# First-half input loading, constant DMA queue, and the issue order of the first up-projection weight preparation in a fused HGRN2, windowed-attention and conv-FFN layer

A Trainium2 kernel in Tile, reviewed for correctness before it was run.

## The reference

~~~python
import math
import jax, jax.numpy as jnp
from jax import lax
import numpy as np
D_MODEL = 1024
BATCH = 1
SEQ = 2048
DEPTH = 1
MIX_WIDTH = D_MODEL
HG_HEADS = 4
HG_DK = 128
HG_DV = 128
HG_KEY_WIDTH = HG_HEADS * HG_DK
HG_VAL_WIDTH = HG_HEADS * HG_DV
HG_CHUNK = 64
ATT_HEADS = 8
ATT_KV_HEADS = 2
ATT_GROUP = ATT_HEADS // ATT_KV_HEADS
ATT_HD = 64
ATT_Q_WIDTH = ATT_HEADS * ATT_HD
ATT_KV_WIDTH = ATT_KV_HEADS * ATT_HD
WINDOW = 128
ATT_BLOCK = 128
HG_COLS = 2 * HG_KEY_WIDTH + 2 * HG_VAL_WIDTH
ATT_COLS = ATT_Q_WIDTH + 2 * ATT_KV_WIDTH
IN_COLS = HG_COLS + ATT_COLS
D_FF = 2816
CONV_W = 3
EPS = 1e-6
kernel_name = "hymba_hgrn2_swa_sink_convffn"
def rmsnorm(x, w, eps=EPS):
    xf = x.astype(jnp.float32)
    inv = lax.rsqrt(jnp.mean(xf * xf, axis=-1, keepdims=True) + eps)
    return (xf * inv * w.astype(jnp.float32)).astype(x.dtype)
def hgrn2_chunkwise(q, k, v, log_f):
    B, S, H, DK = q.shape
    DV = v.shape[-1]
    n = S // HG_CHUNK
    def to_chunks(a):
        return a.astype(jnp.float32).reshape(B, n, HG_CHUNK, H, a.shape[-1]).transpose(1, 0, 3, 2, 4)
    qc, kc, vc, gc = to_chunks(q), to_chunks(k), to_chunks(v), to_chunks(log_f)
    causal = jnp.tril(jnp.ones((HG_CHUNK, HG_CHUNK), dtype=bool))[:, :, None]
    def step(state, inp):
        qi, ki, vi, gi = inp
        b = jnp.cumsum(gi, axis=2)
        rel = b[:, :, :, None, :] - b[:, :, None, :, :]
        decay = jnp.exp(jnp.where(causal, rel, -jnp.inf))
        scores = jnp.einsum('bhtk,bhsk,bhtsk->bhts', qi, ki, decay)
        intra = jnp.einsum('bhts,bhsv->bhtv', scores, vi)
        inter = jnp.einsum('bhtk,bhkv->bhtv', qi * jnp.exp(b), state)
        b_last = b[:, :, -1:, :]
        new_state = state * jnp.exp(b_last)[:, :, 0, :, None] + jnp.einsum(
            'bhsk,bhsv->bhkv', ki * jnp.exp(b_last - b), vi)
        return new_state, intra + inter
    state0 = jnp.zeros((B, H, DK, DV), jnp.float32)
    _, out = lax.scan(step, state0, (qc, kc, vc, gc))
    return out.transpose(1, 0, 3, 2, 4).reshape(B, S, H, DV)
def sliding_window_attention_with_sinks(q, k, v, sinks):
    B, S = q.shape[0], q.shape[1]
    nb = S // ATT_BLOCK
    scale = 1.0 / math.sqrt(ATT_HD)
    qb = q.astype(jnp.float32).reshape(B, nb, ATT_BLOCK, ATT_KV_HEADS, ATT_GROUP, ATT_HD)
    def band_keys(a):
        ap = jnp.pad(a.astype(jnp.float32), ((0, 0), (ATT_BLOCK, 0), (0, 0), (0, 0)))
        ap = ap.reshape(B, nb + 1, ATT_BLOCK, ATT_KV_HEADS, ATT_HD)
        return jnp.concatenate([ap[:, :-1], ap[:, 1:]], axis=2)
    kb, vb = band_keys(k), band_keys(v)
    scores = jnp.einsum('bnqhgd,bnkhd->bnhgqk', qb, kb) * scale
    qi = jnp.arange(ATT_BLOCK)[:, None]
    kj = jnp.arange(2 * ATT_BLOCK)[None, :]
    dist = qi + ATT_BLOCK - kj
    band = (dist >= 0) & (dist < WINDOW)
    key_pos = jnp.arange(nb)[:, None] * ATT_BLOCK + jnp.arange(2 * ATT_BLOCK)[None, :] - ATT_BLOCK
    mask = band[None] & (key_pos >= 0)[:, None, :]
    scores = jnp.where(mask[None, :, None, None], scores, -jnp.inf)
    sink = sinks.astype(jnp.float32).reshape(ATT_KV_HEADS, ATT_GROUP)[None, None, :, :, None, None]
    m = jnp.maximum(jnp.max(scores, axis=-1, keepdims=True), sink)
    p = jnp.exp(scores - m)
    denom = jnp.sum(p, axis=-1, keepdims=True) + jnp.exp(sink - m)
    out = jnp.einsum('bnhgqk,bnkhd->bnqhgd', p / denom, vb)
    return out.reshape(B, S, ATT_HEADS * ATT_HD)
def causal_depthwise_conv(a, w, b):
    C = a.shape[-1]
    y = lax.conv_general_dilated(
        a, w[:, None, :].astype(a.dtype), window_strides=(1,), padding=[(CONV_W - 1, 0)],
        dimension_numbers=('NWC', 'WIO', 'NWC'), feature_group_count=C)
    return y + b.astype(a.dtype)
def setup_inputs(seed: int = 0) -> dict:
    key = jax.random.key(seed)
    ks = jax.random.split(key, 16)
    f32 = jnp.float32
    nrm = lambda k, shape, s: jax.random.normal(k, shape, f32) * s
    return {
        "x": jax.random.normal(ks[0], (BATCH, SEQ, D_MODEL), f32),
        "norm_mix_w": 1.0 + nrm(ks[1], (DEPTH, D_MODEL), 0.02),
        "w_in": nrm(ks[2], (DEPTH, D_MODEL, IN_COLS), D_MODEL ** -0.5),
        "b_attn": nrm(ks[3], (DEPTH, ATT_COLS), 0.02),
        "lb_logits": nrm(ks[4], (DEPTH + 1, HG_KEY_WIDTH), 0.1),
        "hg_norm_w": 1.0 + nrm(ks[5], (DEPTH, HG_DV), 0.02),
        "sinks": nrm(ks[6], (DEPTH, ATT_HEADS), 0.5),
        "w_out": nrm(ks[7], (DEPTH, MIX_WIDTH, D_MODEL), MIX_WIDTH ** -0.5),
        "norm_ffn_w": 1.0 + nrm(ks[8], (DEPTH, D_MODEL), 0.02),
        "w_gate": nrm(ks[9], (DEPTH, D_MODEL, D_FF), D_MODEL ** -0.5),
        "w_up": nrm(ks[10], (DEPTH, D_MODEL, D_FF), D_MODEL ** -0.5),
        "conv_w": nrm(ks[11], (DEPTH, CONV_W, D_FF), CONV_W ** -0.5),
        "conv_b": nrm(ks[12], (DEPTH, D_FF), 0.02),
        "w_down": nrm(ks[13], (DEPTH, D_FF, D_MODEL), D_FF ** -0.5),
        "final_norm_w": 1.0 + nrm(ks[14], (D_MODEL,), 0.02),
    }
def reference(x, norm_mix_w, w_in, b_attn, lb_logits, hg_norm_w, sinks, w_out,
              norm_ffn_w, w_gate, w_up, conv_w, conv_b, w_down, final_norm_w):
    B, S, _ = x.shape
    lb_all = jnp.cumsum(jax.nn.softmax(lb_logits.astype(jnp.float32), axis=0), axis=0)[:DEPTH]
    h = x
    for l in range(DEPTH):
        u = rmsnorm(h, norm_mix_w[l])
        proj = u @ w_in[l]
        hq, hf, hi, hg, att = jnp.split(
            proj, [HG_KEY_WIDTH, 2 * HG_KEY_WIDTH, 2 * HG_KEY_WIDTH + HG_VAL_WIDTH, HG_COLS], axis=-1)
        lb = lb_all[l]
        f = lb + (1.0 - lb) * jax.nn.sigmoid(hf.astype(jnp.float32))
        log_f = jnp.log(f).reshape(B, S, HG_HEADS, HG_DK)
        k_hg = (1.0 - f).reshape(B, S, HG_HEADS, HG_DK)
        q_hg = hq.astype(jnp.float32).reshape(B, S, HG_HEADS, HG_DK) * (HG_DK ** -0.5)
        v_hg = hi.reshape(B, S, HG_HEADS, HG_DV)
        o_hg = hgrn2_chunkwise(q_hg, k_hg, v_hg, log_f)
        o_hg = rmsnorm(o_hg, hg_norm_w[l]).reshape(B, S, HG_VAL_WIDTH)
        o_hg = (o_hg * jax.nn.silu(hg.astype(jnp.float32))).astype(h.dtype)
        att = att + b_attn[l]
        aq, ak, av = jnp.split(att, [ATT_Q_WIDTH, ATT_Q_WIDTH + ATT_KV_WIDTH], axis=-1)
        o_att = sliding_window_attention_with_sinks(
            aq.reshape(B, S, ATT_HEADS, ATT_HD),
            ak.reshape(B, S, ATT_KV_HEADS, ATT_HD),
            av.reshape(B, S, ATT_KV_HEADS, ATT_HD),
            sinks[l]).astype(h.dtype)
        mix = jnp.concatenate([o_hg, o_att], axis=-1)
        h = h + mix @ w_out[l]
        v = rmsnorm(h, norm_ffn_w[l])
        gate = causal_depthwise_conv(v @ w_gate[l], conv_w[l], conv_b[l])
        h = h + (jax.nn.silu(gate) * (v @ w_up[l])) @ w_down[l]
    return rmsnorm(h, final_norm_w)
_drawn_inputs = setup_inputs
def setup_inputs(seed=0):
    import zlib
    import numpy as np
    out = dict(_drawn_inputs(seed))
    spreads = {}
    factors = {'norm_mix_w': 2.805,
     'b_attn': 12.252,
     'hg_norm_w': 5.616,
     'sinks': 64.0,
     'norm_ffn_w': 4.266,
     'conv_b': 5.941,
     'final_norm_w': 23.56}
    for name, (base, spread) in spreads.items():
        noise = np.random.default_rng([zlib.crc32(name.encode()), seed]).standard_normal(out[name].shape)
        drawn = base * np.exp(spread * noise) if base else spread * noise
        out[name] = __import__('jax').numpy.asarray(drawn.astype(out[name].dtype))
    for name, factor in factors.items():
        out[name] = (out[name] * factor).astype(out[name].dtype)
    return out
~~~

## The kernel before

This version passed the check below.

Parts that the change does not touch are left out, as marked.

~~~python
import math
from contextlib import ExitStack
import concourse.bass as bass
import concourse.tile as tile
from concourse import mybir
from concourse._compat import with_exitstack
F32 = mybir.dt.float32
F32R = mybir.dt.float32r
U32 = mybir.dt.uint32
I32 = mybir.dt.int32
AF = mybir.ActivationFunctionType
ALU = mybir.AluOpType
AX = mybir.AxisListType
PSUM = bass.MemoryType.PSUM
P = 128
D = 1024
KT = D // P
S = 2048
HALF = 1024
NH = S // HALF
TT = HALF // P
NB = HALF // 512
HG = 4
ATT_J = 4
HD = 64
FF = 2816
FT = FF // P
EPS = 1e-6
PIECES = [2, 2, 2, 2, 2, 1]
OPS = ["B11", "T1", "B21", "T2", "T3", "B22", "T4"]
QUADS = ["A11", "A12", "A21", "A22"]
PRODUCTS = [("P1", "A11", "B11"), ("P5", "S1", "T1"), ("P6", "S2", "T2"), ("P3", "S4", "B22"),
            ("P7", "S3", "T3"), ("P2", "A12", "B21"), ("P4", "A22", "T4")]
AFTER = {2: 'po'}
ORDER = ("f0 q0 l0 qa0 v0 s0 sc0 w0 pv0 p0 f1 q1 l1 g0 pw0 w1 qa1 g1 sc1 f2 s1 q2 p1 qa2 m0 pv1 pw1 l2 v1 "
         "s2 sc2 f3 m5 q3 g2 p2 pv2 pw2 qa3 m6 m1 sc3 l3 m4 m2 s3 g3 pv3 p3 pw3").split()
LEVELS = [1, 2, 4, 8, 16, 32, 64]
NEG = -1.0e30
UT = 7
RAW = 3
VB = 2
@with_exitstack
def hymba_layer(ctx: ExitStack, tc: tile.TileContext, a: dict, out: bass.AP, rows_out: bass.AP):
    nc = tc.nc
    def pool(name, bufs=1, space=None, stack=ctx, **kw):
        if space is not None:
            kw["space"] = space
        return stack.enter_context(tc.tile_pool(name=name, bufs=bufs, **kw))
    cp = pool("const")
    xp = pool("x")
    wp = pool("w")
    hp = pool("h")
    sp = pool("small", bufs=2)
# ... lines 54 to 58 left out
    def ps(kind, name):
        return spaces[kind].tile([P, 512], F32, tag=kind, name=name)
    aux = ("hg", "at")
    def halves():
        return [(b, slice(b * 512, (b + 1) * 512)) for b in range(NB)]
    nmw = cp.tile([P, KT], F32, name="nmw")
    nc.scalar.dma_start(nmw, a["norm_mix_w"])
    ones = cp.tile([P, P], F32, name="ones")
    nc.vector.memset(ones, 1.0)
    warm = cp.tile([P, 1], F32, name="warm")
    nc.scalar.activation(warm, ones[:, 0:1], AF.Sigmoid)
    ident = cp.tile([P, P], F32, name="ident")
    nc.gpsimd.memset(ident, 1.0)
    nc.gpsimd.affine_select(out=ident, in_=ident, compare_op=ALU.is_equal, fill=0.0,
                            base=0, pattern=[[-1, P]], channel_multiplier=1)
    state = cp.tile([P, HG, P], F32, name="state")
    nc.vector.memset(state, 0.0)
    halo = cp.tile([P, FT, 2], F32, name="halo")
    nc.vector.memset(halo, 0.0)
    kc = cp.tile([P, 2, P], F32R, name="kcarry")
    vc = cp.tile([P, P], F32, name="vcarry")
    class C:
        pass
    marks = {}
    def constants():
        C.own = cp.tile([P, P], F32, name="own")
        C.ownT = cp.tile([P, P], F32, name="ownT")
        C.prevT = cp.tile([P, P], F32, name="prevT")
        for t, op, sgn in ((C.own, ALU.is_ge, 1), (C.ownT, ALU.is_ge, -1), (C.prevT, ALU.is_gt, 1)):
            nc.gpsimd.memset(t, 1.0)
            nc.gpsimd.affine_select(out=t, in_=t, compare_op=op, fill=0.0, base=0,
                                    pattern=[[-sgn, P]], channel_multiplier=sgn)
        C.lmask = {}
        for m in LEVELS[:5]:
            t = cp.tile([P, 2, 64], F32, name=f"lmask{m}")
            nb = 64 // m
            nc.gpsimd.memset(t, 1.0)
            for side in range(2):
                ts = t[:, side]
                nc.gpsimd.affine_select(out=ts, in_=ts, compare_op=ALU.is_ge, fill=0.0, base=-side * m,
                                        pattern=[[-2 * m, nb], [0, m]], channel_multiplier=1)
                nc.gpsimd.affine_select(out=ts, in_=ts, compare_op=ALU.is_ge, fill=0.0, base=m - 1 + side * m,
                                        pattern=[[2 * m, nb], [0, m]], channel_multiplier=-1)
            C.lmask[m] = t
        battn = C.battn = cp.tile([P, 6], F32, name="battn")
        nc.scalar.dma_start(battn, a["b_attn"])
        C.bq = cp.tile([P, ATT_J], F32, name="bq")
        nc.vector.tensor_scalar(C.bq, battn[:, 0:ATT_J], 0.125, None, op0=ALU.mult)
        C.hgw = cp.tile([P, 1], F32, name="hgw")
        nc.scalar.dma_start(C.hgw, a["hg_norm_w"])
        C.sinkb = cp.tile([P, ATT_J, 2], F32, name="sinkb")
        nc.scalar.dma_start(C.sinkb.rearrange("p j k -> p (j k)"), a["sinks"].to_broadcast([P, 8]))
        C.nfw = cp.tile([P, KT], F32, name="nfw")
        nc.scalar.dma_start(C.nfw, a["norm_ffn_w"])
        C.fnw = cp.tile([P, KT], F32, name="fnw")
        nc.scalar.dma_start(C.fnw, a["final_norm_w"])
        C.cw = cp.tile([P, FT, 4], F32, name="cw")
        nc.scalar.dma_start(C.cw, a["conv"])
        lbl = cp.tile([P, 2, HG], F32, name="lbl")
        nc.scalar.dma_start(lbl, a["lb_logits"])
        lbm = cp.tile([P, HG], F32, name="lbm")
        nc.vector.tensor_tensor(lbm, lbl[:, 0], lbl[:, 1], op=ALU.max)
        lbe = cp.tile([P, 2, HG], F32, name="lbe")
        nc.vector.tensor_tensor(lbe, lbl, lbm.unsqueeze(1).to_broadcast([P, 2, HG]), op=ALU.subtract)
        nc.scalar.activation(lbe, lbe, AF.Exp)
        nc.vector.tensor_tensor(lbm, lbe[:, 0], lbe[:, 1], op=ALU.add)
        nc.vector.reciprocal(lbm, lbm)
        C.lb = cp.tile([P, HG], F32, name="lb")
        nc.vector.tensor_tensor(C.lb, lbe[:, 0], lbm, op=ALU.mult)
        C.omlb = cp.tile([P, HG], F32, name="omlb")
        nc.vector.tensor_scalar(C.omlb, C.lb, -1.0, 1.0, op0=ALU.mult, op1=ALU.add)
    made = []
    def rsqrt(ss, n, scale, keep=None):
        ms = sp.tile([P, n], F32, tag=f"ms{n}", name="ms")
        nc.vector.tensor_scalar(ms, ss, scale, EPS, op0=ALU.mult, op1=ALU.add)
        y = sp.tile([P, n], F32, tag=f"y{n}{keep}", name="y")
# ... lines 135 to 138 left out
        t = sp.tile([P, n], F32, tag=f"t{n}", name="t")
        for _ in range(3):
            nc.vector.tensor_tensor(t, y, y, op=ALU.mult)
            nc.vector.tensor_tensor(t, t, ms, op=ALU.mult)
            made.append(nc.vector.scalar_tensor_tensor(y, t, 1.5, y, op0=ALU.add, op1=ALU.mult))
        return y
    def raw4(src):
        t = wp.tile([P, D], F32, tag="raw", name="raw", bufs=RAW)
        if src is not None:
            nc.sync.dma_start(t, src)
        return t
    def prep(src, slots=False, parts=(slice(0, D),)):
        raw = raw4(None)
        hi, lo = [hp.tile([P, D], F32R, tag="m", name=f"w{t}", bufs=KT) if slots else
                  wp.tile([P, D], F32R, tag=t, name=f"w{t}", bufs=2) for t in ("hi", "lo")]
        for c in parts:
            nc.sync.dma_start(raw[:, c], src[:, c])
            nc.scalar.copy(hi[:, c], raw[:, c])
            nc.vector.tensor_tensor(lo[:, c], raw[:, c], hi[:, c].bitcast(F32), op=ALU.subtract)
        return hi, lo
    def unit(src, X, name, order=range(KT), kind="mm", then={}, in_turn=False):
        hi, lo = src if isinstance(src, tuple) else prep(src)
        o = [ps(aux[b] if kind == "aux" else kind, f"{name}{b}") for b in range(NB)]
# ... lines 162 to 173 left out
    def new_x():
        return (xp.tile([P, HALF], F32R, tag="xh", name="XH", bufs=KT),
                xp.tile([P, HALF], F32R, tag="xl", name="XL", bufs=KT))
    def split(src, w=None, eng=None, dst=None):
        h, l = dst or new_x()
        if w is None:
            nc.scalar.copy(h, src)
            (eng or nc.vector).tensor_tensor(l, src, h.bitcast(F32), op=ALU.subtract)
        else:
            nc.scalar.activation(h, src, AF.Identity, scale=w)
            nc.vector.scalar_tensor_tensor(l, src, w, h.bitcast(F32), op0=ALU.mult, op1=ALU.subtract)
        return h, l
    class Stats:
        def __init__(self, acc, sq=None, eng=None, k=0):
            self.acc, self.sq, self.eng, self.k = acc, sq, eng or [nc.vector], k
        def halves(self):
            n = self.acc.shape[-1] // 2
            return [Stats(self.acc[:, i * n:(i + 1) * n], self.sq, self.eng, self.k) for i in range(2)]
        def add(self, src):
            t = self.acc if self.k == 0 else self.sq()[:, 0:src.shape[-1]] if self.sq else src
            nc.scalar.activation(t, src, AF.Square)
            if self.k:
                self.eng[self.k % len(self.eng)].tensor_tensor(self.acc, self.acc, t, op=ALU.add)
            self.k += 1
        def inverse(self, keep):
            n = self.acc.shape[-1]
            nt = n // P
            st = ps("hg", "pst")
            for c in range(nt):
                nc.tensor.matmul(st[:, c:c + 1], self.acc[:, c * P:(c + 1) * P], ones[:, 0:1],
                                 start=True, stop=True)
            self.rs = rsqrt(st[:, 0:nt], nt, 1.0 / D, keep)
            return made[-1]
        def spread(self, bank=None):
            n = self.acc.shape[-1]
            w = min(n, 512)
            for b in range(n // w):
                pb = ps(aux[b % 2 if bank is None else bank], "pinv")[:, 0:w]
                for c in range(w // P):
                    i = b * w // P + c
                    nc.tensor.transpose(pb[:, c * P:(c + 1) * P], self.rs[:, i:i + 1].to_broadcast([P, P]), ident)
                if bank is not None:
                    return pb
                nc.scalar.copy(self.acc[:, b * w:(b + 1) * w], pb)
    def inv_tile():
        return xp.tile([P, HALF], F32, tag="inv", name="invb", bufs=1)
    def slot(name):
        return hp.tile([P, HALF], F32, tag="m", name=name, bufs=KT)
    def load(hf, X, stage, W=None):
        st = Stats(inv_tile())
        for kt in range(KT):
            first = W is not None and kt == 0
            if W is not None and kt < 2:
                W.append(prep(a["w_att"][ATT_J + kt], parts=(slice(0, P), slice(P, D)) if first else (slice(0, D),)))
            x = stage()
            X.append(new_x())
            for c in [bs for _, bs in halves()] if first else [slice(0, HALF)]:
                nc.sync.dma_start(x[:, c], a["xP"][kt, :, hf * HALF + c.start:hf * HALF + c.stop])
                split(x[:, c], nmw[:, kt:kt + 1], dst=[t[:, c] for t in X[kt]])
            st.add(x)
            yield st
    def first_unit(X, W, i, then={}):
        return unit(W[i] if W else a["w_att"][ATT_J + i], X, "kv", then=then)
    def blocks(t, turn=False):
        v = t.rearrange("p (g r) -> p g r", r=32)
        return v[:, :, ::-1] if turn else v
    def across(t, base, dims):
        v = t[:, :]
        return bass.AP(v.tensor, v.offset + base, [list(v.ap[0])] + dims)
    def rows(kv):
        return slice(kv * HD, (kv + 1) * HD)
    def att_keys(hf, kv, invb, p):
        KS = p.tile([P, 2, P + HALF], F32R, name="KS")
        V = p.tile([P, 1 + TT, P], F32, name="V")
        if hf:
            nc.vector.tensor_copy(KS[:, :, 0:P], kc)
            nc.vector.tensor_copy(V[:, 0], vc)
        kT, vT = [p.tile([P, HALF], F32, tag="f", name=n, bufs=2) for n in ("kT", "vT")]
        for jj, dst in ((ATT_J, kT), (ATT_J + 1, vT)):
            o = kv[jj - ATT_J]
            for b, bs in halves():
                nc.vector.tensor_tensor(blocks(dst[:, bs], b), blocks(o[b]), blocks(invb[:, bs]), op=ALU.mult)
                nc.scalar.activation(dst[:, bs], dst[:, bs], AF.Identity, bias=C.battn[:, jj:jj + 1])
        for kv in range(2):
            r, other = rows(kv), rows(1 - kv)
            nc.scalar.copy(KS[r, kv, P:], kT[r])
            nc.vector.tensor_tensor(KS[other, kv, P:], kT[r], KS[r, kv, P:].bitcast(F32), op=ALU.subtract)
        for b in range(NB):
            pv = ps("at", "pv")
            for i in range(4):
                t0 = (b * 4 + i) * P
                nc.tensor.transpose(pv[:, i * P:(i + 1) * P], vT[:, t0:t0 + P], ident)
            nc.scalar.copy(V[:, 1 + 4 * b:5 + 4 * b].rearrange("p a b -> p (a b)"), pv)
        if hf + 1 < NH:
            nc.vector.tensor_copy(kc, KS[:, :, HALF:HALF + P])
            nc.vector.tensor_copy(vc, V[:, TT])
        return KS, V
    def attend(hf, j, X, invb, KS, V, mix, p):
        o = unit(a["w_att"][j], X, "q")
        qT = slot(f"att{j}")
        for b, bs in halves():
            nc.vector.scalar_tensor_tensor(blocks(qT[:, bs], b), blocks(o[b]), 0.125, blocks(invb[:, bs]),
# ... lines 276 to 279 left out
        for g in range(NB):
            sc = p.tile([P, 2, 4, P], F32, tag="sc", name="sc", bufs=2)
            gs = slice(g * 512, (g + 1) * 512)
            for kv in range(2):
                r, other = rows(kv), rows(1 - kv)
                qh, ql = [p.tile([P, 512], F32R, tag="pp", name=n, bufs=4) for n in ("qh", "ql")]
# ... lines 286 to 309 left out
            m = p.tile([P, 2, 4], F32, tag="mx", name="m", bufs=2)
# ... lines 311 to 314 left out
            es = p.tile([P, 2, 4], F32, tag="es", name="es", bufs=2)
            nc.vector.tensor_tensor(es, sk, m, op=ALU.subtract)
            nc.vector.tensor_scalar(m, m, -1.0, None, op0=ALU.mult)
            den = p.tile([P, 2, 4], F32, tag="den", name="den", bufs=2)
# ... lines 319 to 328 left out
        for g, sc in enumerate(scs):
            pm = []
            for kv in range(2):
                pm.append([p.tile([P, 4, P], F32, tag="pp", name=n, bufs=4) for n in ("po", "pp")])
# ... lines 333 to 358 left out
    def hgrn(hf, h, X, invb, vs, WG, gates, mix, p, fu=None):
        fu = fu or unit(a["w_f"][h], X, "f")
        f = p.tile([P, HALF], F32, tag="f", name="f", bufs=2)
# ... lines 362 to 371 left out
        K = p.tile([P, HALF], F32, tag="K", name="K", bufs=2)
        nc.vector.tensor_scalar(K, f, -1.0, 1.0, op0=ALU.mult, op1=ALU.add)
        Q = p.tile([P, HALF], F32, tag="Q", name="Q", bufs=2)
        nc.vector.tensor_tensor(Q, q, f, op=ALU.mult)
        ST = p.tile([P, TT, P], F32, tag="t4", name="ST", bufs=2)
# ... lines 377 to 384 left out
        def gate():
            gu = unit(WG.get(h, a["w_g"][h]), X, "g")
            s = p.tile([P, HALF], F32, tag="f", name="sg", bufs=2)
            t = p.tile([P, HALF], F32, tag="f", name="ug", bufs=2) if late else q
# ... lines 389 to 395 left out
        F = f
        for m in LEVELS:
            nb = HALF // (2 * m)
            pl = ps("hg", "plev")
            if m < 32:
                n, nu = 64 // m, TT // 2
                far, near = [[512 - m, 2], [P, nu], [2 * m, n], [1, m]], [[512 + m, 2], [P, nu], [2 * m, n], [1, m]]
                G = p.tile([P, 512], F32, tag="G", name="G", bufs=2)
# ... lines 404 to 424 left out
            Fn = p.tile([P, nb], F32, tag=f"F{m}", name=f"F{m}", bufs=1)
            nc.vector.tensor_tensor(Fn, Fv[:, :, 0], Fv[:, :, 1], op=ALU.mult)
            F = Fn
# ... lines 428 to 438 left out
        Kn = p.tile([P, TT, P], F32, tag="t4", name="Kn", bufs=2)
# ... lines 440 to 445 left out
        SS = p.tile([P, TT, P], F32, tag="SS", name="SS", bufs=1)
# ... lines 447 to 458 left out
        on = p.tile([P, TT, P], F32, tag="t4", name="on", bufs=2)
        ss = p.tile([P, TT], F32, tag="ss", name="ss", bufs=2)
# ... lines 461 to 471 left out
        else:
            mix[h] = g
        for b, bs in halves():
            nc.vector.tensor_tensor(on[:, 4 * b:4 * b + 4], po[b].rearrange("p (i t) -> p i t", i=4),
                                    rs[:, 4 * b:4 * b + 4].unsqueeze(2).to_broadcast([P, 4, P]), op=ALU.mult)
        for b, bs in halves():
            pt = ps("hg", "pot")
            for i in range(4):
                nc.tensor.transpose(pt[:, i * P:(i + 1) * P], on[:, 4 * b + i], ident)
            if late:
                nc.scalar.activation(blocks(q[:, bs]), blocks(pt, b), AF.Identity, scale=C.hgw)
            else:
                nc.vector.scalar_tensor_tensor(blocks(g[:, bs]), blocks(pt, b), C.hgw, blocks(g[:, bs]),
                                               op0=ALU.mult, op1=ALU.mult)
            if h == HG - 1:
                hi, lo = mix[h]
                nc.scalar.copy(hi[:, bs], g[:, bs])
                nc.vector.tensor_tensor(lo[:, bs], g[:, bs], hi[:, bs].bitcast(F32), op=ALU.subtract)
        nc.vector.tensor_copy(state[:, h], SS[:, TT - 1])
        yield
    def project_v(hf, pr, X, rs, p):
        v = [p.tile([P, TT, P], F32, tag="v", name="v", bufs=VB) for _ in range(2)]
        parts = [prep(a["w_v"][pr, s]) for s in range(2)]
        for tt in range(TT):
            o = ps("mm", "pvv")
            t = slice(tt * P, (tt + 1) * P)
            for kt in range(KT):
                hi, lo = parts[kt // 4]
                xh, xl = X[kt]
                c = slice((kt % 4) * 256, (kt % 4 + 1) * 256)
                nc.tensor.matmul(o[:, 0:256], xh[:, t], hi[:, c], start=kt == 0, stop=False)
                nc.tensor.matmul(o[:, 0:256], xl[:, t], hi[:, c], start=False, stop=False)
                nc.tensor.matmul(o[:, 0:256], xh[:, t], lo[:, c], start=False, stop=kt == KT - 1)
            for i in range(2):
                nc.scalar.activation(v[i][:, tt], o[:, i * P:(i + 1) * P], AF.Identity, scale=rs[:, tt:tt + 1])
        return v
    def split_into(h, l, src, eng=None):
        nc.scalar.copy(h, src)
        (eng or nc.vector).tensor_tensor(l, src, h.bitcast(F32), op=ALU.subtract)
    class Operands:
        def __init__(self, p):
            self.p, self.t = p, {}
        def get(self, op, i):
            if (op, i // 2) not in self.t:
                if op in ("B11", "T1", "B21"):
                    pl, tags, n = self.p, ("xh2", "xl2"), 6
                else:
                    pl, tags, n = xp, ("xh", "xl"), KT
                self.t[op, i // 2] = [pl.tile([P, 2, 512], F32R, tag=t, name=op, bufs=n) for t in tags]
            h, l = self.t[op, i // 2]
            return h[:, i % 2], l[:, i % 2]
    def out_proj(hf, M, p):
        order = [0, 4, 1, 5, 2, 6, 7, 3]
        lo, hi = slice(0, 512), slice(512, HALF)
        acc = inv_tile()
        st = Stats(acc)
        sts = [Stats(acc[:, bs], lambda: p.tile([P, 512], F32, tag="ut", name="sq", bufs=UT)) for _, bs in halves()]
        ops = Operands(p)
        ops.get("B11", 0)
        kept, v = [], []
        W = [prep(a["w_out"][d], d == 2) for d in range(3)]
        first = None
        for d in range(KT):
            t = slot(f"h{d}")
            nc.sync.dma_start(t, a["xT"][d, :, hf * HALF:(hf + 1) * HALF])
            if d == KT - 2:
                W += [prep(a["w_out"][k]) for k in (d, d + 1)]
                first = prep_pair(a["w_gate"][0], a["w_gate"][1],
                                  lambda n, shape=[P, D]: p.tile(shape, F32R, tag="dd" if n == "dd" else "ga", name=n,
                                                                 bufs=1 if n == "dd" else 2),
                                  lambda n: p.tile([P, 512], F32, tag="ut", name=n, bufs=UT))
            if d >= len(W):
                W.append(prep(a["w_out"][d]))
            with tc.issue_after(marks[AFTER[d]].ins) if d in AFTER else ExitStack():
                o = unit(W[d], M, "pop", order, "at" if d == 2 else "mm", in_turn=d == KT - 1)
            k = dp.tile([P, HALF], F32, name=f"keep{hf}{d}")
            kept.append(k)
            u = v[d - 4] if d >= 4 else None
            w = [t[:, bs] if d < KT - 1 else p.tile([P, 512], F32, tag="ut", name="v7", bufs=UT) for _, bs in halves()]
            for b, bs in halves():
                nc.vector.tensor_tensor(t[:, bs], t[:, bs], o[b], op=ALU.add)
                sts[b].add(t[:, bs])
                nc.sync.dma_start(k[:, bs], t[:, bs])
                nc.scalar.activation(w[b], t[:, bs], AF.Identity, scale=C.nfw[:, d:d + 1])
                if d >= 4 and b == 0:
                    split_into(*ops.get("B21", d - 4), w[0])
            v.append(t)
            if d < 4:
                split_into(*ops.get("B11", d), t[:, lo])
                t1 = p.tile([P, 512], F32, tag="ut", name="t1", bufs=UT)
                nc.vector.tensor_tensor(t1, t[:, hi], t[:, lo], op=ALU.subtract)
                split_into(*ops.get("T1", d), t1)
                continue
            nc.vector.tensor_tensor(u[:, hi], w[1], u[:, hi], op=ALU.subtract)
            nc.vector.tensor_tensor(u[:, lo], u[:, hi], u[:, lo], op=ALU.add)
            nc.vector.tensor_tensor(w[0], w[0], u[:, lo], op=ALU.subtract)
        for op, base, part in (("T2", 0, lo), ("T3", 0, hi), ("B22", 4, hi), ("T4", 4, lo)):
            for i in range(4):
                split_into(*ops.get(op, i), w[op == "B22"] if base + i == KT - 1 else v[base + i][:, part])
        return kept, ops, st, first
    def prep_pair(src1, src2, home=None, ut=None):
        r1, r2 = raw4(src1), raw4(src2)
        lo, hi = slice(0, 512), slice(512, D)
        def ring():
            return (wp.tile([P, D], F32R, tag="hi", name="whi", bufs=2),
                    wp.tile([P, D], F32R, tag="lo", name="wlo", bufs=2))
        def m(name, shape=[P, D], dt=F32R):
            return hp.tile(shape, dt, tag="m", name=name, bufs=KT)
        A = None if home else ring()
        if A:
            split_into(*A, r1)
        if home:
            S1, S2, S4 = [ut(n) for n in ("S1", "S2", "S4")]
        else:
            S = m("S", [P, D], F32)
            S1, S2, S4 = S[:, lo], S[:, hi], r1[:, hi]
        B = Sh, Sl = [(home or m)(n) for n in ("Sh", "Sl")]
        nc.vector.tensor_tensor(S1, r2[:, lo], r2[:, hi], op=ALU.add)
        nc.vector.tensor_tensor(S2, S1, r1[:, lo], op=ALU.subtract)
        nc.vector.tensor_tensor(r2[:, lo], r1[:, lo], r2[:, lo], op=ALU.subtract)
        nc.vector.tensor_tensor(S4, r1[:, hi], S2, op=ALU.subtract)
        if home:
            split_into(Sh[:, hi], Sl[:, hi], S2)
            split_into(Sh[:, lo], Sl[:, lo], S1)
        else:
            split_into(Sh, Sl, S)
        if not A:
            A = ring()
            split_into(*A, r1)
        R = ring()
        split_into(*R, r2)
        dd = (home or m)("dd" if home else "S4", [P, 2, 512])
        split_into(dd[:, 0], dd[:, 1], S4)
        cut = lambda t, c: (t[0][:, c], t[1][:, c])
        return {"A11": cut(A, lo), "A12": cut(A, hi), "S1": cut(B, lo), "S2": cut(B, hi),
                "S3": cut(R, lo), "A22": cut(R, hi), "S4": (dd[:, 0], dd[:, 1])}
    def pair_unit(W, ops, p, evac, then={}, ahead=False):
# ... lines 609 to 617 left out
        def out(o, name):
            t = p.tile([P, 512], F32, tag="ut", name=name, bufs=UT)
            nc.scalar.copy(t, o)
            return t
        X = ps("mm", "X")
        prod(X, "A11", "B11")
        s1 = out(X, "s1")
        Y = ps("hg", "Y")
        if ahead:
            prod(Y, "S1", "T1")
        Z = ps("at", "Z")
        prod(Z, "A12", "B21")
        evac(0, 0, Z, s1)
        prod(X, "S2", "T2", True)
        u2 = out(X, "u2")
        if not ahead:
            prod(Y, "S1", "T1")
        s5 = out(Y, "s5")
        prod(X, "S3", "T3", True)
        u3 = out(X, "u3")
        evac(1, 1, u3, s5)
        prod(Y, "S4", "B22", True)
        evac(0, 1, Y, u2)
        prod(X, "A22", "T4", True)
        evac(1, 0, X, None)
    def gate_up(hf, ops, hs, nxt, p):
        acts = {op: [dp.tile([P, n, 512], F32, name=f"act{hf}{op}{i}") for i, n in enumerate(PIECES)] for op in OPS}
        lo, hi = slice(0, 512), slice(512, HALF)
        invb = hs.acc
        srcs = [w[2 * pr:2 * pr + 2] for pr in range(FT // 2) for w in (a["w_gate"], a["w_up"])]
        for pr in range(FT // 2):
            f0 = 2 * pr
            W, nxt = nxt, None
            ga = [p.tile([P, 2 + HALF], F32, tag="ga", name="ga", bufs=2) for _ in range(2)]
            def gate(i, j, x, y):
                dst = ga[i][:, 2 + j * 512:2 + (j + 1) * 512]
                iv = invb[:, j * 512:(j + 1) * 512]
                if y is not None:
                    nc.vector.tensor_tensor(dst, x, y, op=ALU.add)
                    x = dst
                later.append(lambda: nc.vector.tensor_tensor(dst, x, iv, op=ALU.mult))
                if pr:
                    flush()
            def flush():
                while later:
                    later.pop(0)()
            later = []
            then = {"S3": lambda: hs.inverse("h"), "A22": lambda: (hs.spread(), flush())} if pr == 0 else {}
            nxt = prep_pair(srcs[2 * pr + 1][0], srcs[2 * pr + 1][1])
            pair_unit(W, ops, p, gate, then, pr == 0)
            flush()
            ys = []
            for i in range(2):
                ft, g = f0 + i, ga[i]
                nc.scalar.copy(g[:, 0:2], halo[:, ft])
                nc.scalar.copy(halo[:, ft], g[:, HALF:HALF + 2])
                y = slot("y")
                nc.scalar.activation(y, g[:, 2:2 + HALF], AF.Identity, scale=C.cw[:, ft, 2:3], bias=C.cw[:, ft, 3:4])
                for w in (1, 0):
                    nc.vector.scalar_tensor_tensor(y, g[:, w:w + HALF], C.cw[:, ft, w:w + 1], y,
                                                   op0=ALU.mult, op1=ALU.add)
                nc.scalar.activation(y, y, AF.Silu)
                nc.vector.tensor_tensor(y, y, invb, op=ALU.mult)
                ys.append(y)
            def up(i, j, x, y):
                dst = ys[i][:, j * 512:(j + 1) * 512]
                if y is not None:
                    nc.vector.tensor_tensor(y, x, y, op=ALU.add)
                    x = y
                nc.vector.tensor_tensor(dst, x, dst, op=ALU.mult)
            W = nxt
            if pr + 1 < FT // 2:
                nxt = prep_pair(srcs[2 * pr + 2][0], srcs[2 * pr + 2][1])
            pair_unit(W, ops, p, up)
            y1, y2 = ys
            dst = {op: acts[op][pr // 2][:, pr % 2] for op in OPS}
            tt = slot("T13")
            nc.sync.dma_start(dst["B11"], y1[:, lo])
            nc.sync.dma_start(dst["B21"], y2[:, lo])
            nc.sync.dma_start(dst["B22"], y2[:, hi])
            nc.vector.tensor_tensor(tt[:, lo], y1[:, hi], y1[:, lo], op=ALU.subtract)
            nc.sync.dma_start(dst["T1"], tt[:, lo])
            nc.vector.tensor_tensor(tt[:, hi], y2[:, hi], y1[:, hi], op=ALU.subtract)
            nc.sync.dma_start(dst["T3"], tt[:, hi])
            nc.vector.tensor_tensor(y1[:, lo], tt[:, hi], y1[:, lo], op=ALU.add)
            nc.sync.dma_start(dst["T2"], y1[:, lo])
            nc.vector.tensor_tensor(y2[:, lo], y2[:, lo], y1[:, lo], op=ALU.subtract)
            nc.sync.dma_start(dst["T4"], y2[:, lo])
        return acts
    def down(hf, kept, acts, p):
        lo, hi = slice(0, 512), slice(512, HALF)
        final = hf + 1 == NH
        NP = len(PIECES)
        todo = [(name, w, t, j) for name, w, t in PRODUCTS for j in range(NP)]
        S = {}
        def w_raw(q, j, home=(p, "xl2", 6)):
            pl, tag, n = home
            t = pl.tile([P, PIECES[j], 512], F32, tag=tag, name="wr", bufs=n)
            nc.sync.dma_start(t, a["w_down"][QUADS.index(q), :, 2 * j:2 * j + PIECES[j]])
            return t
        def w_op(w, j):
            if w == "S1":
                r1, r2 = w_raw("A21", j), w_raw("A22", j)
                t = S[j] = p.tile([P, PIECES[j], 512], F32, tag="xh2", name="S", bufs=6)
# ... lines 722 to 734 left out
        def prep_piece(k):
            name, w, op, j = todo[k]
            raw = wp.tile([P, PIECES[j], 512], F32, tag="raw", name="raw", bufs=RAW)
# ... lines 738 to 747 left out
            for t, (pl, tags, n) in zip((raw, src), homes):
                h, l = [pl.tile([P, PIECES[j], 512], F32R, tag=g, name=g + "d", bufs=n) for g in tags]
# ... lines 750 to 761 left out
        def add(t, o):
            nc.vector.tensor_tensor(t, t, o, op=ALU.add)
        def done(st, d, bs):
            st.add(hh[d][:, bs])
            weigh(d, bs)
        def product(k, o, d, cols=slice(0, 512)):
            name, _, _, j = todo[k]
            (ah, al), (wh, wl) = ready[k]
# ... lines 770 to 779 left out
        if final:
            fw = p.tile([P, 512], F32, name="fw")
# ... lines 782 to 784 left out
        for k, (name, _, _, j) in enumerate(todo):
            if k + 2 < len(todo):
                ready[k + 2] = prep_piece(k + 2)
            if j == 0:
# ... lines 789 to 794 left out
                if name == "P3":
                    acc = inv_tile() if final else wp.tile([P, HALF], F32, tag="raw", name="sums", bufs=RAW)
                    s1, s2 = [Stats(acc[:, bs], lambda: p.tile([P, 512], F32, tag="ut", name="fsq", bufs=UT))
                              for bs in (lo, hi)]
                if name == "P2" and not final:
                    stage = iter(("xh2", "xl2") * (KT // 2))
                    loading = load(hf + 1, X, lambda: p.tile([P, HALF], F32, tag=next(stage), name="x", bufs=6))
# ... lines 802 to 845 left out
    def last_rows(hf, hh, st, fw, ready, pieces, p, then):
        base = None
        def ut(name, n=512):
            return p.tile([P, n], F32, tag="ut", name=name, bufs=UT)
        def small(name):
            return sp.tile([P, 1], F32, tag=name, name=name)
        for tb in range(4):
# ... lines 853 to 857 left out
            for n, k in enumerate(pieces):
                then.pop((tb, n), lambda: None)()
                if (tb, n) == (0, 4):
# ... lines 861 to 864 left out
                    base = sp.tile([P, 4], F32, tag="base", name="base")
                    nc.vector.tensor_scalar(base, sb[:, 0:4], 1.0 / D, EPS, op0=ALU.mult, op1=ALU.add)
                    half = sp.tile([P, 4], F32, tag="half", name="half")
# ... lines 868 to 875 left out
                for i in range(wh.shape[1]):
                    l = k == pieces[-1] and i + 1 == wh.shape[1]
                    nc.tensor.matmul(o, ah[:, i, ts], wh[:, i], start=False, stop=False, skip_group_check=True)
                    nc.tensor.matmul(o, ah[:, i, ts], wl[:, i], start=False, stop=False, skip_group_check=True)
                    nc.tensor.matmul(o, al[:, i, ts], wh[:, i], start=False, stop=l, skip_group_check=True)
            ss, sq = small("ssr"), ut("sqr")
            nc.scalar.activation(sq, o, AF.Square, accum_out=ss)
            ms, mh, y, t = small("msr"), small("mhr"), small("yr"), small("tr")
            nc.vector.tensor_scalar(ms, ss, 1.0 / D, base[:, tb:tb + 1], op0=ALU.mult, op1=ALU.add)
            yi = y.bitcast(I32)
            nc.vector.tensor_scalar(yi, ms.bitcast(I32), 1, None, op0=ALU.logical_shift_right)
# ... lines 887 to 891 left out
            r = sq
            for c in (slice(0, 256), slice(256, 512)):
                nc.vector.scalar_tensor_tensor(r[:, c], o[:, c], y, fw[:, c], op0=ALU.mult, op1=ALU.mult)
                nc.sync.dma_start(rows_out[tb, :, c], r[:, c])
            if tb == 3:
                for c in (slice(0, 256), slice(256, 512)):
                    nc.scalar.activation(y1[:, c], y1[:, c], AF.Identity, scale=y)
                    nc.scalar.dma_start(rows_out[4, :, c], y1[:, c])
            def spread(tb=tb, ts=ts, y=y):
                inv = ps("at", "pinv")
                nc.tensor.transpose(inv[:, 0:P], y.to_broadcast([P, P]), ident)
                for d in range(4):
                    h = hh[d][:, ts]
                    nc.vector.tensor_tensor(h, h, inv[:, 0:P], op=ALU.mult)
                    nc.sync.dma_start(out[d, :, hf * HALF + tb * P:hf * HALF + (tb + 1) * P], h)
            then[(tb + 1, 3)] = spread
    def finish(hf, hh, st, bs, eng, inv=None):
        for d in range(KT):
            t = hh[d][:, bs]
            nc.vector.tensor_tensor(t, t, st.acc if inv is None else inv, op=ALU.mult)
            eng.dma_start(out[d, :, hf * HALF + bs.start:hf * HALF + bs.stop], t)
    X, W = [], []
    for xs in load(0, X, lambda: slot("x"), W):
        pass
    kv = [first_unit(X, W, i) for i in range(2)]
    constants()
    xs.inverse("x")
    f0 = unit(a["w_f"][0], X, "f", kind="aux", then={4: xs.spread})
    nxt = X, kv, xs.acc, xs.rs, f0
    for hf in range(NH):
        X, kv, invb, rs, f0 = nxt
        with ExitStack() as st:
            p = pool(f"mix{hf}", stack=st, reuse_waits="tile")
            KS, V = att_keys(hf, kv, invb, p)
            mix = [None] * KT
            vs = []
# ... lines 928 to 930 left out
            for name in ORDER:
                stage, n = name[:-1], int(name[-1])
                if stage in ("f", "q", "l", "s", "p"):
                    next(heads[n])
                elif stage in ("qa", "sc", "pv", "pw"):
                    next(pairs[n])
                elif stage == "g":
                    gates[n]()
                elif stage == "w":
                    WG[n] = prep(a["w_g"][n])
                elif stage == "v":
                    vs += project_v(hf, n, X, rs, p)
                else:
                    M[n] = split(mix[n])
            M[7], M[3] = mix[7], mix[3]
        with ExitStack() as st:
            p = pool(f"ffn{hf}", stack=st, reuse_waits="tile")
            kept, ops, hs, first = out_proj(hf, M, p)
            acts = gate_up(hf, ops, hs, first, p)
            nxt = down(hf, kept, acts, p)
def _layout(i):
    import numpy as np
# ... lines 953 to 991 left out
def kernel(**inputs):
# ... lines 993 to 997 left out
    aps = {k[3:]: nc.dram_tensor(k, v.shape, mybir.dt.from_np(v.dtype), kind="ExternalInput").ap()
           for k, v in arrays.items()}
    out = nc.dram_tensor("out", (KT, P, S), F32, kind="ExternalOutput").ap()
    rows = nc.dram_tensor("rows", (5, P, 512), F32, kind="ExternalOutput").ap()
# ... lines 1002 to 1011 left out
~~~

## The change

The change shortens two start-up stretches. A dedicated `load_first` interleaves half-width pieces of the two key/value weight tiles with the x tiles. It also holds the squared-sum work three tiles back, so that the splits feeding the first matmuls go first.
The constant loads move from the ScalarE queue to the SP queue, leaving ScalarE free for splits. At the first FFN pair, the up-projection weight loads start early, while the VectorE work that prepares them is ordered behind the T2 operand splits which the running gate product needs sooner.

~~~diff
--- before.py
+++ after.py
@@ -33,8 +33,9 @@
             ("P7", "S3", "T3"), ("P2", "A12", "B21"), ("P4", "A22", "T4")]
 AFTER = {2: 'po'}
 ORDER = ("f0 q0 l0 qa0 v0 s0 sc0 w0 pv0 p0 f1 q1 l1 g0 pw0 w1 qa1 g1 sc1 f2 s1 q2 p1 qa2 m0 pv1 pw1 l2 v1 "
          "s2 sc2 f3 m5 q3 g2 p2 pv2 pw2 qa3 m6 m1 sc3 l3 m4 m2 s3 g3 pv3 p3 pw3").split()
+UP_AFTER = 'T2'
 LEVELS = [1, 2, 4, 8, 16, 32, 64]
 NEG = -1.0e30
 UT = 7
 RAW = 3
@@ -100,23 +101,23 @@
                 nc.gpsimd.affine_select(out=ts, in_=ts, compare_op=ALU.is_ge, fill=0.0, base=m - 1 + side * m,
                                         pattern=[[2 * m, nb], [0, m]], channel_multiplier=-1)
             C.lmask[m] = t
         battn = C.battn = cp.tile([P, 6], F32, name="battn")
-        nc.scalar.dma_start(battn, a["b_attn"])
+        nc.sync.dma_start(battn, a["b_attn"])
         C.bq = cp.tile([P, ATT_J], F32, name="bq")
         nc.vector.tensor_scalar(C.bq, battn[:, 0:ATT_J], 0.125, None, op0=ALU.mult)
         C.hgw = cp.tile([P, 1], F32, name="hgw")
-        nc.scalar.dma_start(C.hgw, a["hg_norm_w"])
+        nc.sync.dma_start(C.hgw, a["hg_norm_w"])
         C.sinkb = cp.tile([P, ATT_J, 2], F32, name="sinkb")
-        nc.scalar.dma_start(C.sinkb.rearrange("p j k -> p (j k)"), a["sinks"].to_broadcast([P, 8]))
+        nc.sync.dma_start(C.sinkb.rearrange("p j k -> p (j k)"), a["sinks"].to_broadcast([P, 8]))
         C.nfw = cp.tile([P, KT], F32, name="nfw")
-        nc.scalar.dma_start(C.nfw, a["norm_ffn_w"])
+        nc.sync.dma_start(C.nfw, a["norm_ffn_w"])
         C.fnw = cp.tile([P, KT], F32, name="fnw")
-        nc.scalar.dma_start(C.fnw, a["final_norm_w"])
+        nc.sync.dma_start(C.fnw, a["final_norm_w"])
         C.cw = cp.tile([P, FT, 4], F32, name="cw")
-        nc.scalar.dma_start(C.cw, a["conv"])
+        nc.sync.dma_start(C.cw, a["conv"])
         lbl = cp.tile([P, 2, HG], F32, name="lbl")
-        nc.scalar.dma_start(lbl, a["lb_logits"])
+        nc.sync.dma_start(lbl, a["lb_logits"])
         lbm = cp.tile([P, HG], F32, name="lbm")
         nc.vector.tensor_tensor(lbm, lbl[:, 0], lbl[:, 1], op=ALU.max)
         lbe = cp.tile([P, 2, HG], F32, name="lbe")
         nc.vector.tensor_tensor(lbe, lbl, lbm.unsqueeze(1).to_broadcast([P, 2, HG]), op=ALU.subtract)
@@ -218,23 +219,45 @@
     def inv_tile():
         return xp.tile([P, HALF], F32, tag="inv", name="invb", bufs=1)
     def slot(name):
         return hp.tile([P, HALF], F32, tag="m", name=name, bufs=KT)
-    def load(hf, X, stage, W=None):
+    def load(hf, X, stage):
         st = Stats(inv_tile())
         for kt in range(KT):
-            first = W is not None and kt == 0
-            if W is not None and kt < 2:
-                W.append(prep(a["w_att"][ATT_J + kt], parts=(slice(0, P), slice(P, D)) if first else (slice(0, D),)))
             x = stage()
             X.append(new_x())
-            for c in [bs for _, bs in halves()] if first else [slice(0, HALF)]:
-                nc.sync.dma_start(x[:, c], a["xP"][kt, :, hf * HALF + c.start:hf * HALF + c.stop])
-                split(x[:, c], nmw[:, kt:kt + 1], dst=[t[:, c] for t in X[kt]])
+            nc.sync.dma_start(x, a["xP"][kt, :, hf * HALF:(hf + 1) * HALF])
+            split(x, nmw[:, kt:kt + 1], dst=X[kt])
             st.add(x)
             yield st
+    def load_first(X, W):
+        st = Stats(inv_tile())
+        wait, todo = [], {0: [(0, 0, 512)], 1: [(1, 0, 512)], 2: [(0, 512, D), (1, 512, D)]}
+        raws = [raw4(None) for _ in range(2)]
+        W += [[wp.tile([P, D], F32R, tag=t, name=f"w{t}", bufs=2) for t in ("hi", "lo")] for _ in range(2)]
+        def weights(n):
+            for u, c0, c1 in todo.pop(n, ()):
+                c = slice(c0, c1)
+                hi, lo = W[u]
+                nc.sync.dma_start(raws[u][:, c], a["w_att"][ATT_J + u][:, c])
+                nc.scalar.copy(hi[:, c], raws[u][:, c])
+                nc.vector.tensor_tensor(lo[:, c], raws[u][:, c], hi[:, c].bitcast(F32), op=ALU.subtract)
+        weights(0)
+        for kt in range(KT):
+            x = slot("x")
+            X.append(new_x())
+            for c in [bs for _, bs in halves()] if kt == 0 else [slice(0, HALF)]:
+                nc.sync.dma_start(x[:, c], a["xP"][kt, :, c])
+                split(x[:, c], nmw[:, kt:kt + 1], dst=[t[:, c] for t in X[kt]])
+            weights(kt + 1)
+            wait.append(x)
+            if kt >= 3:
+                st.add(wait.pop(0))
+        for x in wait:
+            st.add(x)
+        return st
     def first_unit(X, W, i, then={}):
-        return unit(W[i] if W else a["w_att"][ATT_J + i], X, "kv", then=then)
+        return unit(tuple(W[i]) if W else a["w_att"][ATT_J + i], X, "kv", then=then)
     def blocks(t, turn=False):
         v = t.rearrange("p (g r) -> p g r", r=32)
         return v[:, :, ::-1] if turn else v
     def across(t, base, dims):
@@ -506,9 +529,9 @@
                 nc.scalar.activation(v[i][:, tt], o[:, i * P:(i + 1) * P], AF.Identity, scale=rs[:, tt:tt + 1])
         return v
     def split_into(h, l, src, eng=None):
         nc.scalar.copy(h, src)
-        (eng or nc.vector).tensor_tensor(l, src, h.bitcast(F32), op=ALU.subtract)
+        return (eng or nc.vector).tensor_tensor(l, src, h.bitcast(F32), op=ALU.subtract)
     class Operands:
         def __init__(self, p):
             self.p, self.t = p, {}
         def get(self, op, i):
@@ -566,12 +589,13 @@
             nc.vector.tensor_tensor(u[:, lo], u[:, hi], u[:, lo], op=ALU.add)
             nc.vector.tensor_tensor(w[0], w[0], u[:, lo], op=ALU.subtract)
         for op, base, part in (("T2", 0, lo), ("T3", 0, hi), ("B22", 4, hi), ("T4", 4, lo)):
             for i in range(4):
-                split_into(*ops.get(op, i), w[op == "B22"] if base + i == KT - 1 else v[base + i][:, part])
+                marks[op] = split_into(*ops.get(op, i),
+                                       w[op == "B22"] if base + i == KT - 1 else v[base + i][:, part])
         return kept, ops, st, first
-    def prep_pair(src1, src2, home=None, ut=None):
-        r1, r2 = raw4(src1), raw4(src2)
+    def prep_pair(src1, src2, home=None, ut=None, raws=None):
+        r1, r2 = raws or (raw4(src1), raw4(src2))
         lo, hi = slice(0, 512), slice(512, D)
         def ring():
             return (wp.tile([P, D], F32R, tag="hi", name="whi", bufs=2),
                     wp.tile([P, D], F32R, tag="lo", name="wlo", bufs=2))
@@ -662,9 +686,11 @@
                 while later:
                     later.pop(0)()
             later = []
             then = {"S3": lambda: hs.inverse("h"), "A22": lambda: (hs.spread(), flush())} if pr == 0 else {}
-            nxt = prep_pair(srcs[2 * pr + 1][0], srcs[2 * pr + 1][1])
+            raws = [raw4(srcs[2 * pr + 1][i]) for i in range(2)]
+            with ExitStack() if pr else tc.issue_after(marks[UP_AFTER].ins):
+                nxt = prep_pair(None, None, raws=raws)
             pair_unit(W, ops, p, gate, then, pr == 0)
             flush()
             ys = []
             for i in range(2):
@@ -910,10 +936,9 @@
             t = hh[d][:, bs]
             nc.vector.tensor_tensor(t, t, st.acc if inv is None else inv, op=ALU.mult)
             eng.dma_start(out[d, :, hf * HALF + bs.start:hf * HALF + bs.stop], t)
     X, W = [], []
-    for xs in load(0, X, lambda: slot("x"), W):
-        pass
+    xs = load_first(X, W)
     kv = [first_unit(X, W, i) for i in range(2)]
     constants()
     xs.inverse("x")
     f0 = unit(a["w_f"][0], X, "f", kind="aux", then={4: xs.spread})
~~~

## The check

The check is the build for the chip, then a run in the instruction-level simulator with its race detector on. The run must end, and the outputs must be finite and agree with the reference within bounds. The ways it can end:

A. it passes
B. a data race: two accesses to the same memory (SBUF, PSUM or DRAM) that nothing orders, a PSUM bank conflict among them
C. a semaphore race: a wait that different increments can meet, or an increment or clear that is not ordered with a wait and can change what the wait sees
D. deadlock or hang: instructions wait on each other for ever, whether the build finds the cycle, the simulator stops, or the run times out
E. NaN or inf turns up in an output or on the way
F. wrong values: finite, but they differ from the reference by more than the check allows
G. a read of memory that was never written or still holds another tile's data, or an access out of bounds
H. the build refuses the kernel: no space, an operand or instruction that the hardware rules do not allow, or a check of the builder such as low-precision accumulation
I. the chip stops the program with an error

## The review, before the run

**Ordering edge in `gate_up` (most risk).** `with ExitStack() if pr else tc.issue_after(marks[UP_AFTER].ins)` makes every VectorE instruction of the first up `prep_pair` follow the last T2 split. A cycle would need T2 to depend on that `prep_pair`.
- T2 writes `xh`/`xl` tiles, 8 slots each. T2, T3, B22 and T4 take two each, 8 in all. The slots come free as the out-projection matmuls finish with M, and all of those are emitted earlier.
- The up pair takes `raw` (2 of 3 slots), `hi`/`lo` rings and four `m` slots. T2 takes none of these.
- Its ScalarE copy into `whi` has no edge and may take a ring slot early, with the matching `lo` waiting for T2. That is harmless, because nothing T2 reads needs a further ring slot.
- The gate's `A` ring is read by A11·B11 and A12·B21, and both precede S2·T2 on TensorE. The up ring can therefore be granted without a loop.

The mark is fresh in each half: `marks[op] = split_into(...)` runs in `out_proj` before that half's `gate_up`. `split_into` now returns the VectorE instruction. The same kind of return value is already kept in `made`, and `issue_after(marks[...].ins)` is already used in `out_proj`. The edge only adds order, so data dependencies stay tracked as before.

**`raws` passed in.** `raws or (raw4(src1), raw4(src2))` unpacks a two-element list, and the sources are the same `srcs[2 * pr + 1][0]` and `[1]`. The DMAs stay at the same point in code order, so the `raw` tag sequence is unchanged.

**`load_first` coverage.** `todo` gives (0, 0–512), (1, 0–512), then 512–1024 for both units. `weights(0)` runs before the loop, and `weights(kt + 1)` reaches 1 and 2. All 1024 columns of both `hi` and `lo` are written before the `kv` units are emitted. First writes go hi0, lo0, hi1, lo1, matching two slots per tag. The two raws fit in three slots, leaving one for `f0`.

**Partial writes.** A DMA into the second half of `raws[u]` after a read of its first half is the same pattern as the old `prep` with `parts`.

**Stats delay.** Adds happen at kt = 3..7 for x0..x4, then x5, x6, x7 in the trailing loop, eight in all. The first writes `acc` directly and the rest square in place, as before. Each square is emitted after that tile's split, so the in-place write is a tracked write-after-read. Eight x tiles use exactly the eight `m` slots, so no x tile waits on a delayed add. The order of summation is unchanged, and so are the numbers.

**Types.** `W` holds lists, while `unit` tests `isinstance(src, tuple)`; `tuple(W[i])` closes that. `W +=` extends the caller's list in place. `load` loses its `W` argument, and the remaining visible caller in `down` passes only three. The slice `a["xP"][kt, :, c]` is right for half 0, the only half this function loads.

**Constants on SP.** Destinations are fresh tiles in the `const` pool, written once, so none of these DMAs waits for a slot. The Trainium skill's "DMA: Bandwidth & Descriptors" page puts SP and ACT on the same hardware descriptor path and the same 16 engines, so the broadcast of `sinks` stays legal. Each consumer still waits through Tile's semaphores.

**PSUM and space.** No bank, accumulation flag or pool size changes, and no new tags appear.

Least trust: the `issue_after` block around the first up `prep_pair`. It holds VectorE but not ScalarE while ring and `m` slots are contested, so a missed slot cycle there would stop the build. The traced tags give no such cycle.

Chances: A 90%, B 2%, C 1%, D 4%, E 0.5%, F 1%, G 0.5%, H 1%, I 0%.

Forecast: A.

## The result

The version passed the check. It also gave the right result on a Trainium2 chip.

## Which parts matter

Each of these was run through the same check:

- the change without its part at lines 104 to 104 (from `nc.scalar.dma_start(battn, a["b_attn"])`) of the kernel before: passed the check

## Why

**The new VectorE edge.** In the first pair of each half, `issue_after(marks[UP_AFTER].ins)` holds the up `prep_pair`'s VectorE instructions behind the last T2 split. A deadlock would need T2 to wait, directly or not, on that `prep_pair`. In code order, T2, T3, B22 and T4 are all split in `out_proj`, before `gate_up` emits the up pair, so the edge points the same way as the code.

The slots point the same way too.
- `hi`/`lo` have two slots each. The gate pair's A and R rings hold them first. The up pair's first ring reuses the gate's A, whose last reader is `prod(Z, "A12", "B21")`. Its second reuses the gate's R, which is read until `prod(X, "A22", "T4", True)`.
- So the up R ring waits for T3 and T4, which earlier code produces and which nothing in the up pair holds up.
- `m` has eight slots. By the end of `out_proj` they belong to h0 to h7. T2 and T3 read h0 to h3, and B22 and T4 read h4 to h6. The operands taken from h7 were written to `ut` tiles.
- The up pair wants four `m` slots (`S`, `Sh`, `Sl`, `S4`). h7 can be released without any of these splits, while the others wait for splits that come earlier in code.

Had the mark been a VectorE instruction that depends on the up pair's prepared weights, or one behind a slot that pair still holds, the edge would have closed a loop. Had `split_into` gone on returning nothing, `.ins` would have failed in Python. The `T2` entry of `marks` is rewritten in each half before use.

**Weight coverage in `load_first`.** `todo` writes columns 0–512 of unit 0, then 0–512 of unit 1, then 512–1024 of both. `weights(0)` stands before the loop, and `weights(kt + 1)` fires keys 1 and 2 on the first two trips. A missing range would have left columns of `hi` and `lo` unwritten, which the simulator fills with NaN. Both tags have two slots for two tiles, and `raw` has three for two, so no first write waits.

**Deferred squares.** `wait.pop(0)` runs at kt = 3 to 7 for x0 to x4, and the trailing loop adds x5 to x7, which makes eight. After the first tile, `add` squares its source in place, so it must follow that tile's `split`; every add is emitted after it. Without the trailing loop, three tiles would be missing from the norm. Without a slot for each x, a late add would have held up later loads; there are eight of each.

**Type test.** `unit` accepts prepared weights only through `isinstance(src, tuple)`, and `W` now holds lists. `tuple(W[i])` keeps them out of `prep`.

**Constants on SP.** Each destination is a fresh `const` tile written once, so no slot is waited for, and consumers stay ordered by tracked dependencies. Returning the `battn` load to the ScalarE queue also passed, so that queue choice does not decide correctness.

**Not settled.** No run isolates the `issue_after` edge, the split weight loads or the deferred squares; the account of those rests on reading. Whether any of it saves time is not run.

## On a chip

A simulator pass does not by itself settle what the chip does. The Trainium skill's "VectorE: DVE Perf Modes" page, for one, reports stale reads measured on trn2 where a VectorE instruction reads what the one before it wrote without a wait. The result states that this version also gave the right answer on a Trainium2 chip. How many such runs were made is not shown.

## The review in hindsight

The forecast was right. The step that decided it was asking what T2 would have to depend on for the new edge to close a loop, then following the slots T2 and the up pair take, together with the counts of column ranges and squares in `load_first`.

Two gaps remain in that trace. "The up ring can therefore be granted without a loop" was shown only for the gate's A ring. The R ring, held until the product of A22 with T4, was not followed, though it too resolves, because T4 is split earlier in code.

"T2 takes none of these" holds for allocation, but the eight `h` tiles occupy every `m` slot, and T2 reads some of them. Counting them shows that, apart from the slot h7 gives up, the up pair's slots wait on splits emitted earlier and not the reverse.

## What to carry to other kernels

When an ordering edge is added between engine instructions, list the tiles each side first writes and the tiles it only reads, then check that every slot wait and the new edge point the same way in code order. Count each tag against its slots, including the ring that is released last.

When a load is cut into pieces and its statistics are put off, add up the column ranges and the deferred items, the trailing ones included. Check also that an in-place update still comes after the last read of the old value.
